# A change to a kernel

A Trainium2 kernel in Tile. Each change is traced through the code before it is run; then its result is given, and at the end why.

## The inputs

From the reference program:

~~~python
D_MODEL = 2048
BATCH = 1
SEQ = 512
DEPTH = 1
CHUNK = 64
PLE_DIM = 256
EPS = 1e-6
ATT_HEAD_DIM = 64
ATT_WIDTH = D_MODEL // 2
ATT_HEADS = ATT_WIDTH // ATT_HEAD_DIM
BAND_CHUNKS = 9
MAX_REL_DIST = 256
GLA_HEADS = 4
GLA_WIDTH = D_MODEL // 2
GLA_DV = GLA_WIDTH // GLA_HEADS
GLA_KEY_WIDTH = GLA_WIDTH // 2
GLA_DK = GLA_KEY_WIDTH // GLA_HEADS
GLA_GATE_RANK = 16
GLA_GATE_TAU = 16.0
MIX_WIDTH = ATT_WIDTH + GLA_WIDTH
IN_SPLITS = (ATT_WIDTH, ATT_WIDTH, ATT_WIDTH,
             GLA_KEY_WIDTH, GLA_KEY_WIDTH,
             GLA_WIDTH, GLA_WIDTH,
             GLA_GATE_RANK)
IN_PROJ_WIDTH = sum(IN_SPLITS)
D_FF = 5632
CONV_WIDTH = 3
kernel_name = "hybrid_chunked_attn_gla_convffn_ple"
_drawn_inputs = setup_inputs
def setup_inputs(seed: int = 0) -> dict:
    key = jax.random.key(seed)
    ks = jax.random.split(key, 20)
    f32 = jnp.float32
    def nrm(k, shape, scale):
        return jax.random.normal(k, shape, f32) * scale
    def gain(k, shape):
        return 1.0 + 0.05 * jax.random.normal(k, shape, f32)
    return {
        "x": nrm(ks[0], (BATCH, SEQ, D_MODEL), 1.0),
        "p": nrm(ks[1], (DEPTH, BATCH, SEQ, PLE_DIM), 1.0),
        "norm_mix_w": gain(ks[2], (DEPTH, D_MODEL)),
        "w_in": nrm(ks[3], (DEPTH, D_MODEL, IN_PROJ_WIDTH), D_MODEL ** -0.5),
        "att_rel_bias": nrm(ks[4], (DEPTH, ATT_HEADS, 2 * MAX_REL_DIST + 1), 0.3),
        "w_gla_gate_up": nrm(ks[5], (DEPTH, GLA_GATE_RANK, GLA_KEY_WIDTH), GLA_GATE_RANK ** -0.5),
        "b_gla_gate": nrm(ks[6], (DEPTH, GLA_KEY_WIDTH), 0.5),
        "gla_norm_w": gain(ks[7], (DEPTH, GLA_DV)),
        "w_out": nrm(ks[8], (DEPTH, MIX_WIDTH, D_MODEL), MIX_WIDTH ** -0.5),
        "norm_ffn_w": gain(ks[9], (DEPTH, D_MODEL)),
        "w_ffn_up": nrm(ks[10], (DEPTH, D_MODEL, 2 * D_FF), D_MODEL ** -0.5),
        "w_ffn_conv": nrm(ks[11], (DEPTH, CONV_WIDTH, 2 * D_FF), CONV_WIDTH ** -0.5),
        "b_ffn_conv": nrm(ks[12], (DEPTH, 2 * D_FF), 0.02),
        "w_ffn_down": nrm(ks[13], (DEPTH, D_FF, D_MODEL), D_FF ** -0.5),
        "norm_ple_w": gain(ks[14], (DEPTH, D_MODEL)),
        "w_ple_gate": nrm(ks[15], (DEPTH, D_MODEL, D_MODEL), D_MODEL ** -0.5),
        "w_ple_proj": nrm(ks[16], (DEPTH, PLE_DIM, D_MODEL), PLE_DIM ** -0.5),
        "final_norm_w": gain(ks[17], (D_MODEL,)),
    }
def setup_inputs(seed=0):
    import zlib
    import numpy as np
    out = dict(_drawn_inputs(seed))
    spreads = {}
    factors = {'gla_norm_w': 2.707, 'b_ffn_conv': 4.21, 'norm_ple_w': 21.289, 'att_rel_bias': 3.219}
    for name, (base, spread) in spreads.items():
        noise = np.random.default_rng([zlib.crc32(name.encode()), seed]).standard_normal(out[name].shape)
        drawn = base * np.exp(spread * noise) if base else spread * noise
        out[name] = __import__('jax').numpy.asarray(drawn.astype(out[name].dtype))
    for name, factor in factors.items():
        out[name] = (out[name] * factor).astype(out[name].dtype)
    return out
~~~

## The kernel

This version passes the check below. Parts that the changes do not touch are left out, as marked.

~~~python
from contextlib import ExitStack
import concourse.bass as bass
import concourse.tile as tile
from concourse import mybir
from concourse.masks import make_identity
from concourse._compat import with_exitstack
F32 = mybir.dt.float32
F32R = mybir.dt.float32r
I32 = mybir.dt.int32
AF = mybir.ActivationFunctionType
ALU = mybir.AluOpType
P = 128
T = 512
D = 2048
KD = D // P
CHUNK = 64
NCH = T // CHUNK
TT = T // P
# ... lines 19 to 37 left out
def encoder_block(ctx: ExitStack, tc: tile.TileContext, A, out):
    nc = tc.nc
    PSUM = bass.MemoryType.PSUM
    cp = ctx.enter_context(tc.tile_pool(name="const", bufs=1))
    tp = ctx.enter_context(tc.tile_pool(name="tmp", bufs=1))
    pg = ctx.enter_context(tc.tile_pool(name="pages", bufs=1))
    dp = ctx.enter_context(tc.tile_pool(name="dram", bufs=1, space=bass.MemoryType.DRAM))
    hp = ctx.enter_context(tc.tile_pool(name="h", bufs=1))
    pp_ = ctx.enter_context(tc.tile_pool(name="banks", bufs=1, space=PSUM, reuse_waits="tile"))
# ... lines 47 to 57 left out
    vec, act, ten = InOrder(nc.vector), InOrder(nc.scalar), InOrder(nc.tensor)
    syn, pool = InOrder(nc.sync), InOrder(nc.gpsimd)
    def in_order(on, loads=False):
        for e in (vec, act, ten):
            e.on = on
        syn.on = pool.on = loads
# ... lines 64 to 70 left out
    for t in range(4):
        pp_.tile([P, T], F32, tag=f"b{t}", name="unused")
    pw = pp_.tile([P, T], F32, tag="b4", name="pw")
# ... lines 74 to 77 left out
    rtok = cp.tile([P, TT], F32, name="rtok")
# ... lines 79 to 81 left out
    def use_rings(new):
# ... lines 83 to 101 left out
    def token_roots(dst):
# ... lines 103 to 134 left out
    def store_pair(xd, k, a, b, t=None):
        t = (page("x", "tp") if t is None else t).rearrange("p (o t) -> p o t", o=4)
        a0, a1, b0, b1 = a[:, 0:256], a[:, 256:512], b[:, 0:256], b[:, 256:512]
# ... lines 138 to 142 left out
        vec.tensor_tensor(ops["N1"], a0, a1, ALU.subtract)
        store("N1")
        vec.tensor_tensor(ops["T3"], b1, a1, ALU.subtract)
        store("T3")
        vec.scalar_tensor_tensor(ops["N2"], ops["N1"], -1.0, b1, ALU.mult, ALU.subtract)
# ... lines 148 to 161 left out
    def aux_bank(name):
        nbank[0] += 1
        return pp_.tile([P, T], F32, tag=aux_tags[nbank[0] % len(aux_tags)], name=name)
    class Stage:
        def __init__(self, name, units, kb, xd, weights, after, sums, edge, last=PLAIN, begin=None, begin_at=0,
                     chained=False, pace=None, late=(), single=False, ends=(None, None)):
# ... lines 168 to 197 left out
        def split(self, op, g, body=True, tails=(0, 1)):
            w = self.n[g] * 256
            t = self.x[op, g]
            raw = t[:, 1, :w]
# ... lines 202 to 313 left out
    def prep_high(i, own=None):
# ... lines 315 to 332 left out
        raw = unit.w[key]
# ... lines 334 to 337 left out
    def prep_low(p):
        if p:
            unit, key, hi, lo, raw = p
            vec.tensor_tensor(lo, raw, hi.bitcast(F32), ALU.subtract)
            used(unit, key)
    banks = [f"b{i}" for i in range(3)]
    def bank(name):
        tag = banks.pop(0)
        return tag, pp_.tile([P, T], F32, tag=tag, name=name)
    def product(unit, prod, at=None, between=None):
# ... lines 348 to 365 left out
    def collect(unit, prod):
# ... lines 367 to 376 left out
        quarter, sign = {"P1": ("C11", 1), "P2": ("C11", 1), "P6": ("C12", 1), "P5": ("C22", -1),
# ... lines 378 to 380 left out
        if quarter not in unit.have:
# ... lines 382 to 401 left out
    def squares(unit, at, c=slice(0, T)):
# ... lines 403 to 408 left out
        def add(s):
# ... lines 410 to 418 left out
    def last_quarter(nxt, col):
        def quarter(unit, name):
            m, s, h = unit.u, int(name[1]) - 1, int(name[2]) - 1
            c = slice(256 * h, 256 * h + 256)
            a0, a1, b0, b1 = (unit.o[:, i // 2, 256 * (i % 2):256 * (i % 2) + 256] for i in range(4))
            if name == "C11":
                t = page("x", "tp").rearrange("p (o t) -> p o t", o=4)
                nxt().tail[unit.last] = dict(R11=a0, R21=b0, R22=b1, N1=t[:, 0, :], T3=t[:, 1, :], N2=t[:, 2, :], T4=t[:, 3, :])
            t = nxt().tail[unit.last]
            def add():
                vec.tensor_tensor(unit.xs[:, s, c], unit.o[:, s, c], unit.xs[:, s, c], ALU.add)
            def scale():
                act.activation(unit.o[:, s, c], unit.xs[:, s, c], AF.Copy, scale=col[:, m + 8 * s:m + 8 * s + 1])
            def parts():
                if name == "C12":
                    vec.tensor_tensor(t["N1"], a0, a1, ALU.subtract)
                    vec.scalar_tensor_tensor(t["N2"], t["N1"], -1.0, b1, ALU.mult, ALU.subtract)
                    vec.tensor_tensor(t["T3"], b1, a1, ALU.subtract)
                if name == "C21":
                    vec.scalar_tensor_tensor(t["T4"], t["N2"], -1.0, b0, ALU.mult, ALU.subtract)
            agenda[now[0] + 1] += [(1, add), (2, scale)]
            agenda[now[0] + 2].append((1, parts))
        return quarter
# ... lines 442 to 448 left out
    def grow(unit):
        nc.gpsimd.dma_start(streams[1][unit.u], unit.o, accum_op=ALU.add)
# ... lines 451 to 453 left out
    held = {}
    def after_up(unit):
# ... lines 456 to 459 left out
        def tap(s, j):
# ... lines 461 to 464 left out
            else:
                d = 2 - j
                vec.scalar_tensor_tensor(c[:, d:], u[:, :T - d], cw[:, blk, j:j + 1], c[:, d:], ALU.mult, ALU.add)
# ... lines 468 to 485 left out
    def after_gate(unit):
        o, xs = unit.o, unit.xs
        return [(0, 1, lambda: vec.tensor_tensor(o, o, rb2, ALU.mult)),
                (0, 2, lambda: act.activation(o, o, AF.Sigmoid)),
                (1, 1, lambda: vec.tensor_tensor(o, o, unit.pp, ALU.mult)),
                (2, 1, lambda: vec.tensor_tensor(xs, xs, o, ALU.add)),
# ... lines 492 to 494 left out
    stages = [Stage("wo", list(range(8)), 8, mixd, blk2(A["w_out"]), after_norm(streams[1], h2d, nffn), "s3", "dma", ends=("memory", None),
                    begin=lambda u: load_x(streams[0], u), begin_at=10, chained=True)]
    order, f0, slots = [], 0, {}
    for ci, n in enumerate(CHUNKS):
        for k in range(n // 2):
            for second in range(2):
                f = f0 + k + second * n // 2
                order.append(f)
                slots[f] = (ci, k, second)
        f0 += n
    stages.append(Stage("up", order, 8, h2d, lambda f, q: A["w_up"][f + FB * (q[1] == "2"), int(q[2]) - 1], after_up,
                        "dma", "dma", ends=("memory", None), chained=True, pace=(22, 5.8), late={-FB: -1, -3: 2, -2: 6, -1: 12}))
    stages[0].quarter = last_quarter(lambda: stages[3], nffn)
    for u in stages[1].units:
        u.slot = slots[u.u]
# ... lines 510 to 533 left out
    def attend(unit):
# ... lines 535 to 540 left out
        def load_e():
            for s in range(2):
                nc.sync.dma_start(bias[0][:, s, :], A["bias"][2 * b + s])
        def mask():
            vec.memset(bias[0][0:64, :, T - CHUNK:T], NEG)
        def load_v():
            M["V"] = tile_("va", T).rearrange("p (k v) -> p k v", k=TT)
            nc.sync.dma_start(M["V"], vad[b])
# ... lines 549 to 557 left out
        def low():
            for s in range(2):
                a, z = slice(s * 64, s * 64 + 64), slice(64 - s * 64, 128 - s * 64)
                vec.scalar_tensor_tensor(M["Q", s][z], o[a, 0, :], 0.125, M["Q", s][a].bitcast(F32), ALU.mult, ALU.subtract)
                vec.tensor_tensor(M["Kl", s][a], o[a, 1, :], M["Kh", s][a].bitcast(F32), ALU.subtract)
# ... lines 563 to 575 left out
        def soft(h):
            t, at = (tile_("scb", 768) if h == 1 else tile_("sc", 1024)), 0
            for s in range(2):
                for i, qt in enumerate(TILES[h]):
                    n = P * (qt + 1)
                    sc = M["sc", s, qt] = t[:, at:at + n]
                    mx = M["mx", s, qt] = tile_("mx", 4, bufs=8)
                    at += n
                    vec.tensor_tensor_reduce(sc, M["psc", s, h][:, 256 * i:256 * i + n], bias[0][:, s, T - n:T], 1.0, -3.0e38,
                                             ALU.add, ALU.max, mx[:, 0:1])
# ... lines 586 to 606 left out
        def values(h):
            if h == 0:
                M["y"] = pp_.tile([P, T], F32, tag="b3", name="py")
            for i, qt in enumerate(TILES[h]):
                for kt in range(qt + 1):
                    for s in range(2):
                        o = (2 * i + kt) * P
                        ten.matmul(M["y"][s * 64:(s + 1) * 64, qt * P:(qt + 1) * P], M["V"][:, kt, s * 64:(s + 1) * 64],
# ... lines 615 to 620 left out
        if b % 2:
            items.append((12, 1, lambda: store_pair(mixd, b // 2, ypair[0][:, 0, :], ypair[0][:, 1, :])))
# ... lines 623 to 633 left out
            vec.tensor_tensor(unit.o, unit.o, M["on"], ALU.mult)
# ... lines 635 to 641 left out
    def front_weights(u, q):
        j = ({"1": u, "2": 8 + u}[q[1]] if u < 8 else 24 + 2 * (u - 8) + (q[1] == "2") if u < 12 else
             {"1": 20, "2": 16}[q[1]] + u - 12)
        return A["w_blk"][j, int(q[2]) - 1]
# ... lines 646 to 648 left out
    embed = Stage("pp", [0, 1, 2, 3], 8, None, lambda u, q: A["w_ple_proj"][u], lambda u: [], "dma", "dma", single=True)
    for u in embed.units:
        u.order, u.uses, u.made = ("PP",), dict(L11=1), set()
    for ci, n in enumerate(CHUNKS):
        stages.append(Stage(f"dn{ci}", list(range(8)), n // 2, gd[ci], blk2(A[f"w_dn{ci}"]),
# ... lines 654 to 656 left out
    stages.append(Stage("pg", list(range(8)), 8, h3d, blk2(A["w_ple_gate"]), after_gate, "dma", "dma", last=HALVES, ends=("memory", None),
# ... lines 658 to 660 left out
    stages[4].quarter = last_quarter(lambda: stages[7], nple)
# ... lines 662 to 667 left out
    for st in stages:
        for group in st.groups:
# ... lines 670 to 673 left out
            need = [[(u, name) for name in (NEEDS[u.sums] if u.stage is not embed else ("L11",))] for u in group]
# ... lines 675 to 678 left out
    for unit, at in ((front.units[13], 1), (front.units[14], -2)):
        place(base[unit] + at)
# ... lines 681 to 684 left out
    for st in stages[2:]:
        for at in (3, *range(16, 7 * len(st.units) - 14, 21)):
            place(base[st.units[0]] + at)
    agenda = [[] for _ in range(len(steps) + 60)]
    now = [0]
    for a, b in zip(stages[2:], stages[3:]):
        i0 = base[a.units[-1]]
        for n, p in enumerate(PLAIN):
            op = PRODUCTS[p][1]
            for g in range(2):
# ... lines 695 to 697 left out
                at = 2 * n + (11 if g else 8)
                k = 3
                if g and b.chained and op in ("R21", "T4"):
                    at, k = max(at, 15), 0 if op == "R21" else 3
                if b.chained and op == "N1":
                    at = 17 + g
                agenda[i0 + start].append((0, lambda b=b, op=op, g=g: b.load(op, g)))
                agenda[i0 + at].append((k, lambda b=b, op=op, g=g: b.split(op, g)))
    i0 = base[front.units[-1]]
    for op, loads, splits, tail in (("R11", (1, 1), ((4, 9), (4, 9)), (8, 1)), ("R21", (6, 6), ((9, 3), (9, 3)), (10, 1)),
                                    ("N2", (11, 7), ((14, 3), (10, 3)), (12, 1)), ("N1", (7, 8), ((12, 3), (13, 3)), (14, 1)),
                                    ("T3", (9, 10), ((14, 3), (15, 3)), (16, 3)), ("R22", (11, 12), ((16, 3), (17, 3)), (18, 3)),
                                    ("T4", (13, 14), ((18, 3), (19, 3)), (20, 3))):
        for g in range(2):
            agenda[i0 + loads[g]].append((0, lambda op=op, g=g: wo.load(op, g)))
            agenda[i0 + splits[g][0]].append((splits[g][1], lambda op=op, g=g: wo.split(op, g, True, (0,) if g else ())))
        agenda[i0 + tail[0]].append((tail[1], lambda op=op: wo.split(op, 1, False, (1,))))
    def embedding_load(raw):
        nc.sync.dma_start(raw.rearrange("p (k t) -> p k t", k=2), A["p"].rearrange("k p t -> p k t"))
        return raw
    def embedding_split(raw):
        t = xtile("N2", 0, "ps")
        ps_[:] = [t[:, 0], t[:, 1]]
        act.activation(ps_[0], raw, AF.Copy)
        vec.tensor_tensor(ps_[1], raw, ps_[0].bitcast(F32), ALU.subtract)
    raws = {}
    agenda[i0 + 2].append((0, lambda: raws.update(p=embedding_load(pg.tile([P, 1024], F32, tag="u0", name="pT")))))
    agenda[i0 + 6].append((1, lambda: embedding_split(raws["p"])))
    def attention_done():
        actx.close()
        late.append(ctx.enter_context(tc.tile_pool(name="late", bufs=1, side="right", reuse_waits="tile")))
        use_rings(BACK_RINGS)
        banks.append("b3")
        free.extend(("r6", "r7", "r8"))
        issue()
        nc.sync.dma_start(cw, A["conv"])
    def more_banks():
        aux_tags[:] = ["b6", "b7"]
        banks.extend(("b4", "b5"))
# ... lines 737 to 739 left out
    for u in front.units[12:]:
        agenda[base[u] + 6].append((1, lambda u=u: scale_gate(u)))
    for i, f in enumerate(sum_chores(summed[:4])):
        agenda[11 + 5 * i].append((0, f))
    for i, f in enumerate(sum_chores(summed[4:])):
        agenda[base[stages[3].units[2]] + 5 * i].append((0, f))
    agenda[base[front.units[11]] + 7 + 12].append((5, attention_done))
    agenda[base[wo.units[0]]].append((0, more_banks))
    for st in stages:
        for group in st.groups:
            for n, u in enumerate(group):
                if st.begin:
# ... lines 752 to 756 left out
                    agenda[base[u] + n + wait].append((0, lambda u=u: u.stage.begin(u)))
    EARLY = {-10: (-3, "R21", 1), -7: (-2, "N2", 0), -6: (-1, "N2", 1)}
# ... lines 759 to 770 left out
    def spare(name):
        tag = free.pop(0)
# ... lines 773 to 778 left out
    def add_gated(unit, s, c):
        o, xs = unit.o[:, s, c], unit.xs[:, s, c]
        vec.tensor_tensor(o, o, unit.pp[:, s, c], ALU.mult)
        vec.tensor_tensor(xs, xs, o, ALU.add)
# ... lines 783 to 786 left out
    for n in range(2):
        agenda[end + 2].append((0, lambda n=n: reload(n)))
    agenda[end + 7].append((0, lambda: reload(2)))
    def gate_times(u):
        o, xs = u.o[:, 0, lo_half], u.xs[:, 0, lo_half]
        vec.tensor_tensor(o, o, u.pp[:, 0, lo_half], ALU.mult)
        vec.tensor_tensor(xs, xs, o, ALU.add)
# ... lines 794 to 796 left out
    def add_square(u, s, c):
        vec.tensor_tensor(acc[:, c], acc[:, c], sq_page[u][:, s, c], ALU.add)
    for n in range(2):
        u = stages[-1].units[n - 2]
        at = end + 4 + n
        agenda[at].append((1, lambda u=u: vec.tensor_tensor(u.o[:, 0, lo_half], u.o[:, 0, lo_half], rb[:, lo_half], ALU.mult)))
        agenda[at + 1].append((2, lambda u=u: act.activation(u.o[:, 0, lo_half], u.o[:, 0, lo_half], AF.Sigmoid)))
        agenda[at + 2].append((1, lambda u=u: gate_times(u)))
        agenda[end + 9].append((2, lambda u=u: square_first(u)))
# ... lines 806 to 811 left out
    def rstd_begin(ms):
        n = ms.shape[1]
        w = tp.tile([P, 4 * TT], F32, tag="tok", name="tok", bufs=2)
        vec.tensor_scalar(w[:, 0:n], ms, 1.0 / D, EPS, ALU.mult, ALU.add)
        act.activation(w[:, n:2 * n], w[:, 0:n], AF.Sqrt)
        return w[:, :4 * n]
    def rstd_end(w):
# ... lines 819 to 821 left out
        vec.tensor_tensor(t, y, y, ALU.mult)
        vec.scalar_tensor_tensor(t, t, -0.5, a, ALU.mult, ALU.mult)
        vec.scalar_tensor_tensor(r, t, 1.5, y, ALU.add, ALU.mult)
        return r
    norm = {}
    def norm_step(i):
        if i == 11:
            norm["ms"] = mean_square(slice(0, T))
        elif i == 12:
            norm["dg"] = tp.tile([P, T], F32, tag="dg", name="dg")
            r = rstd_end(norm["w"])
            for t in range(TT):
                vec.tensor_scalar(norm["dg"][:, t * P:(t + 1) * P], ident, r[:, t:t + 1], None, ALU.mult)
        elif i == 13:
            norm["pb"] = psum_aux("pb")
            ten.matmul(norm["pb"], ones, norm["dg"], start=True, stop=True)
        elif i == 14:
            act.activation(rb, norm["pb"], AF.Copy)
# ... lines 840 to 849 stand in the diff
    def value_load(v, p, j, parts=1):
        raw = V[v]["raw"][p, j] = page("wr", f"wv{v}_{p}{j}_r")
        src = value_page(v, "L21" if p == "P7" else PRODUCTS[p][0], j)
        for i in range(parts):
            c = slice(1024 // parts * i, 1024 // parts * (i + 1))
            syn.dma_start(raw[:, c], src[:, c])
    def sum_load(v, j):
        raw = gt(f"e{j}", 1024) if v == "g" else pg.tile([P, 1024], F32, tag=SUM_TAGS[j], name=f"wva_s{j}")
        V[v]["sum"][j] = raw
        syn.dma_start(raw, value_page(v, "L21", j))
    def sum_more(v, p, j, name):
# ... lines 861 to 870 stand in the diff
                    between()
                c = slice(1024 // parts * i, 1024 // parts * (i + 1))
                act.activation(hi[:, c], raw[:, c], AF.Copy)
                vec.tensor_tensor(lo[:, c], raw[:, c], hi[:, c].bitcast(F32), ALU.subtract)
    def value_step(n):
        if n + 4 < len(vpages) and vpages[n + 4][1] in ("P1", "P2", "P4"):
            value_load(*vpages[n + 4])
        value_split(n + 2)
        for f in plan.get(n, ()):
            f()
        v, prod, j = vpages[n]
        op, b = PRODUCTS[prod][1], PRODUCTS[prod][2] if prod != "P4" else "D"
        if b not in V[v]["banks"]:
            V[v]["banks"][b] = [pp_.tile([P, T], F32, tag=f"b{t}", name=f"v{v}{b}") for t in VALUE_BANKS[v + b]]
        fresh = prod in ("P1", "P2", "P4", "P5")
        hi, lo = V[v]["tiles"].pop((prod, j))
        for i in range(2):
            k = 2 * j + i
            x = front.piece(op, k)
            wh, wl = hi[:, i * T:(i + 1) * T], lo[:, i * T:(i + 1) * T]
            for t in range(2):
                acc2 = V[v]["banks"][b][t]
# ... lines 893 to 898 left out
    def value_slot(v, quarter):
        if (v, quarter) == ("g", "C11"):
            t = gt("t9", 1024)
            return [t[:, 0:T], t[:, T:2 * T]]
        if (v, quarter) == ("a", "C11"):
            return [gt("t8"), gt("S", 768)[:, :T]]
        if (v, quarter) == ("a", "C21"):
            t = gt("t9", 1024)
            return [t[:, 0:T], t[:, T:2 * T]]
        tag = {"C12": "r6", "C22": "u1", "C21": "c0"}[quarter]
        t = pg.tile([P, 2, T], F32, tag=tag, name=f"v{v}{quarter}")
        return [t[:, 0], t[:, 1]]
    def collect_first(v, quarter, b, sign=1):
        dst = V[v]["slots"][quarter] = value_slot(v, quarter)
        for i in range(2):
            act.activation(dst[i], V[v]["banks"][b][i], AF.Copy, scale=float(sign))
    def collect_more(v, quarter, b):
        for d, a in zip(V[v]["slots"][quarter], V[v]["banks"][b]):
            vec.tensor_tensor(d, d, a, ALU.add if quarter[1] == "1" else ALU.subtract)
    def value_scale(v, quarter):
        for i, d in enumerate(V[v]["slots"][quarter]):
            t = 2 * (int(quarter[2]) - 1) + i
            act.activation(d, d, AF.Copy, scale=rtok[:, t:t + 1])
    def value_out(v, quarter, i, on):
        c, t = int(quarter[1]) - 1, 2 * (int(quarter[2]) - 1) + i
        d = V[v]["slots"][quarter][i]
        if v == "g":
# ... lines 926 to 933 stand in the diff
    nc.gpsimd.memset(shim, 0.0)
    sums, minus = shim[:, 0:2 * TT], shim[:, 16:16 + KD // 2]
    xa.append(ctx.enter_context(tc.tile_pool(name="xa", bufs=1, side="right")))
    gctx = ExitStack()
    gp = gctx.enter_context(tc.tile_pool(name="gla", bufs=1, side="right"))
    def gt(tag, cols=T, dt=F32):
        return gp.tile([P, cols], dt, tag=tag, name="g_" + tag)
    causal = gp.tile([P, P], I32, name="causal")
    nc.gpsimd.memset(causal, 1)
    nc.gpsimd.affine_select(causal, causal, pattern=[[1, P]], compare_op=ALU.is_ge, fill=0, base=0, channel_multiplier=-1)
    ones_r = gp.tile([P, P], F32R, name="ones_r")
    dec = [gp.tile([P, 4 * NCH + TT], F32, name=f"dec{h}") for h in range(4)]
    G = {}
    for tag, cols_ in (("t9", 1024), ("t8", T), ("S", 768), *((f"e{i}", 1024) for i in range(4))):
        gt(tag, cols_)
    def gate_loads():
        t = G["raw"] = gt("e2", 1024)
        pool.memset(t[96:P, 0:T], 0.0)
        for i in range(3):
            syn.dma_start(t[32 * i:32 * i + 32, 0:T], A["gate_up"])
        syn.dma_start(t[:, T:T + 256], A["w_gate"])
    def gate_weights():
        act.activation(ones_r, ones, AF.Copy)
        upr, gl = G["raw"][:, 0:T], G["raw"][:, T:T + 256]
        up2, glh, gls = (gt(tag, 1024, F32R) for tag in ("e0", "e1", "e3"))
        G.update(up2=up2, glh=glh, gls=gls)
        up2 = up2[:, 0:T]
        act.activation(up2, upr, AF.Copy)
        vec.tensor_tensor(up2[64:96], upr[64:96], up2[64:96].bitcast(F32), ALU.subtract)
        for g in (glh, gls):
            act.activation(g[:, 512:608], ident[:, 0:96], AF.Copy, scale=0.0)
        gl3 = gl.rearrange("p (k r) -> p k r", r=16)
        g3 = glh[:, :512].rearrange("p (k r) -> p k r", r=32)
        s3 = gls[:, :512].rearrange("p (k r) -> p k r", r=32)
        both = G["raw"][:, 768:896].rearrange("p (k r) -> p k r", r=16)
        vec.tensor_tensor(both, gl3[:, 0:8], gl3[:, 8:16], ALU.add)
        for dst, src in ((g3, gl3), (s3[:, 0:8], both)):
            act.activation(dst[:, :, 0:16], src, AF.Copy)
            vec.tensor_tensor(dst[:, :, 16:32], src, dst[:, :, 0:16].bitcast(F32), ALU.subtract)
        act.activation(s3[:, 8:16], g3[:, 0:8].bitcast(F32), AF.Copy, scale=-1.0)
    held_tiles = {}
    def operand(op, g):
        if (op, g) not in held_tiles:
            held_tiles[op, g] = xtile(op, g, f"in_{op}{g}")
        return held_tiles[op, g]
    def x_load(kt, c):
        syn.dma_start(xslot(kt, "")[:, c], A["x"][kt][:, c])
    def split_weighted(dst, c, src, kt):
        col = nmix[:, kt:kt + 1]
        act.activation(dst[:, 0, c], src, AF.Copy, scale=col)
        vec.scalar_tensor_tensor(dst[:, 1, c], src, col, dst[:, 0, c].bitcast(F32), ALU.mult, ALU.subtract)
# ... lines 985 to 988 left out
    def right(k, half):
        t, o = operand(("R21", "N2")[k // 4], k // 2 % 2), k % 2 * 512
# ... lines 991 to 997 left out
    def differences(k, names):
# ... lines 999 to 1001 left out
        for name in names:
            if name == "N1":
                vec.tensor_tensor(n1, n1, t3, ALU.subtract)
            elif name == "T3":
                vec.scalar_tensor_tensor(t3, b[:, 256:512], plus, t3, ALU.mult, ALU.subtract)
            elif name == "N2":
                if k == 0:
                    mixed_page.append(gt("e3", 1024))
                mixed[k] = (mixed_page[0][:, 0:T] if k == 0 else mixed_page[0][:, T:2 * T] if k == 1 else gt("t8") if k == 2 else
                            gt("S", 768)[:, 0:T] if k == 3 else acc if k == 6 else rb if k == 7 else
                            tp.tile([P, T], F32, tag="sq" if k == 4 else "dg", name="mixed"))
                vec.scalar_tensor_tensor(mixed[k][:, 256:512], b[:, 256:512], neg, n1, ALU.mult, ALU.subtract)
            else:
                vec.scalar_tensor_tensor(mixed[k][:, 0:256], b[:, 0:256], neg, mixed[k][:, 256:512], ALU.mult, ALU.subtract)
    def spread_differences(k, *names):
        t = operand(*H_TAGS[k])
        at = [("N1", "T3", "T4", "N2").index(n) for n in names]
        src = xslot(k, "") if at[0] < 2 else mixed[k]
        o, w = 512 * (at[0] // 2), min(at) % 2 * 256
        w = slice(w, w + 256 * len(at))
        c = slice(o + w.start, o + w.stop)
        act.activation(t[:, 0, c], src[:, w], AF.Copy)
        vec.tensor_tensor(t[:, 1, c], src[:, w], t[:, 0, c].bitcast(F32), ALU.subtract)
        for i, name in zip(at, names):
# ... lines 1026 to 1028 left out
    def token_load(i):
        tokens[i] = page("wr", f"tokens{i}")
        syn.dma_start(tokens[i], A["xt"][i])
    def token_square(i):
        t = tokens.pop(i)
        act.activation(t, t, AF.Square, accum_out=sums[:, i:i + 1])
    def token_store():
        pool.dma_start(rootd.rearrange("t p -> p t"), rtok)
    def token_spread():
        syn.dma_start(rb, rootd.rearrange("t p -> (t p)")[None, :].broadcast_to([P, T]))
    def gate_rank():
        plr = G["plr"] = pp_.tile([P, T], F32, tag="b4", name="plr")
        for half, terms in enumerate(((("R11", "glh", 0), ("R21", "glh", 8)), (("R22", "gls", 0), ("T3", "gls", 8)))):
            c = slice(256 * half, 256 * half + 256)
            for op, g, at in terms:
                for k in range(8):
                    w = G[g][:, 32 * (at + k):32 * (at + k) + P]
                    for i in range(2):
                        ten.matmul(plr[:, c], w, front.piece(op, k)[:, i], start=at == k == i == 0,
                                   stop=at == 8 and k == 7 and i == 1)
    def gate_low():
        lr, lf = tp.tile([P, T], F32R, tag="sq", name="lr"), tp.tile([P, T], F32, tag="dg", name="lf")[0:32]
        G["lr"] = lr
        vec.tensor_tensor(lf, G["plr"][0:32, :], rb[0:32, :], ALU.mult)
        act.activation(lr[0:32], lf, AF.Copy)
        act.activation(lr[64:96], lf, AF.Copy)
        act.activation(lr[96:P], rb[96:P], AF.Copy, scale=0.0)
        vec.tensor_tensor(lr[32:64], lf, lr[0:32].bitcast(F32), ALU.subtract)
        reset = G["reset"] = gt("t8")
        pool.memset(reset, 1.0)
# ... lines 1059 to 1065 stand in the diff
            t = gt(f"e{h}", 1024)
            e = G["e", h] = t[:, 0:T]
            G["m", h] = t[:, T:2 * T]
            act.activation(e, G["pz", h], AF.Abs, bias=bgate[:, h:h + 1])
    def gate_min(hs):
        for h in hs:
            vec.tensor_scalar(G["m", h], G["pz", h], bgate[:, h:h + 1], 0.0, ALU.add, ALU.min)
    def gate_exp(hs):
        for h in hs:
            act.activation(G["e", h], G["e", h], AF.Exp, scale=-1.0)
    def gate_ln(hs):
        for h in hs:
            act.activation(G["e", h], G["e", h], AF.Ln, bias=1.0)
    def gate_sum(hs):
        for h in hs:
            vec.tensor_tensor(G["m", h], G["m", h], G["e", h], ALU.subtract)
    def gate_scan(hs):
        for h in hs:
            vec.tensor_tensor_scan(G["e", h], G["reset"], G["m", h], 0.0, ALU.mult, ALU.add)
    def gate_decay(hs):
        for h in hs:
            e = G["e", h]
            last = e.rearrange("p (c j) -> p c j", j=CHUNK)[:, :, CHUNK - 1:CHUNK]
            act.activation(dec[h][:, 0:NCH].rearrange("p (c j) -> p c j", j=1), last, AF.Exp, scale=1.0 / TAU)
            act.activation(G["m", h], e, AF.Exp, scale=1.0 / TAU)
            act.activation(e, e, AF.Exp, scale=-1.0 / TAU)
    def gate_small(hs):
        for h in hs:
            d = dec[h]
            part = lambda i, n=NCH: d[:, i * NCH:i * NCH + n].rearrange("p (t c) -> p t c", c=2 if n == NCH else 1)
            de, to_end, pair = part(0), part(1), part(4, TT)
            vec.tensor_tensor(pair, de[:, :, 0:1], de[:, :, 1:2], ALU.mult)
            vec.tensor_copy(to_end[:, :, 0:1], pair)
            vec.tensor_copy(to_end[:, :, 1:2], de[:, :, 1:2])
    def linear(unit):
        h = unit.u - 12
        k, q = unit.o[:, 0], unit.o[:, 1]
        en, eb, d = G["e", h], G["m", h], dec[h]
# ... lines 1104 to 1108 left out
        def load_v():
            both = gt("t9", 1024)
            M["V"] = [both[:, i * T:i * T + T].rearrange("p (t v) -> p t v", t=2) for i in range(2)]
            for i in range(2):
                tc.keep_in_program_order(nc.sync.dma_start(M["V"][i], vgd[h][:, 2 * i:2 * i + 2]))
        def scale():
            vec.tensor_tensor(unit.o, unit.o, rb2, ALU.mult)
        def keys():
            vec.tensor_tensor(en, k, en, ALU.mult)
            M["kd"] = gt("t8")
# ... lines 1119 to 1123 left out
        def turn():
# ... lines 1125 to 1130 left out
            for t in range(TT):
                e0, o0 = t * P, t * P + CHUNK
                ten.matmul(pat[0:CHUNK, o0:o0 + CHUNK], k[:, e0:e0 + CHUNK], eb[:, o0:o0 + CHUNK], start=True, stop=True)
        def mask():
            vec.copy_predicated(G["attn"].rearrange("p (t j) -> p t j", j=P), causal[:, None, :].broadcast_to([P, TT, P]),
                                M["pat"].rearrange("p (t j) -> p t j", j=P))
        def turned():
            act.activation(G["kT"], M["pkt"], AF.Copy)
        def from_start():
            vec.tensor_tensor(pairs_(eb)[:, :, 1], pairs_(eb)[:, :, 1], half(0, 0), ALU.mult)
        def updates():
            two = [psum_aux("pu") for _ in range(2)]
            M["pu"] = [two[0][:, 0:256], two[0][:, 256:512], two[1][:, 0:256]]
            for t in range(TT - 1):
                ten.matmul(M["pu"][t], G["kT"][:, token(t)], M["V"][t // 2][:, t % 2], start=True, stop=True)
        def states():
            S = gt("S", 768)
            M["S"] = [None] + [S[:, 256 * t:256 * t + 256] for t in range(3)]
            vec.tensor_copy(M["S"][1], M["pu"][0])
            for t in range(1, TT - 1):
                vec.scalar_tensor_tensor(M["S"][t + 1], M["S"][t], d[:, 4 * NCH + t:4 * NCH + t + 1], M["pu"][t], ALU.mult, ALU.add)
        def outputs():
            M["po"] = [psum_aux("po") for _ in range(2)]
            for v in range(2):
                for t in range(TT):
                    c = slice(v * P, v * P + P)
                    ten.matmul(M["po"][v][:, token(t)], M["V"][t // 2][:, t % 2, c], G["attn"][:, token(t)], start=True, stop=t == 0)
                    if t > 0:
                        ten.matmul(M["po"][v][:, token(t)], M["S"][t][:, c], eb[:, token(t)], start=False, stop=True)
        def out_squares():
            M["s2"] = gt("t8")
# ... lines 1162 to 1164 left out
            else:
                o = gt(f"e{h // 2}", 1024)
# ... lines 1167 to 1172 left out
        def square_sum():
            vec.tensor_tensor(M["s2"], M["s2"], M["sq"], ALU.add)
        def square_high():
            act.activation(G["s"][:, 0], M["s2"], AF.Copy)
        def square_low():
            s = G["s"]
            vec.tensor_tensor(s[:, 1], M["s2"], s[:, 0].bitcast(F32), ALU.subtract)
        def mean():
            M["ms"] = psum_aux("msw")
            for i in range(2):
                ten.matmul(M["ms"], ones_r, G["s"][:, i], start=i == 0, stop=i == 1)
        def root_low():
            M["a"] = acc
            vec.tensor_scalar(M["a"], M["ms"], 1.0 / 256, EPS, ALU.mult, ALU.add)
# ... lines 1187 to 1190 left out
        def root_end():
# ... lines 1192 to 1194 left out
            vec.scalar_tensor_tensor(rg, t, 1.5, rg, ALU.add, ALU.mult)
# ... lines 1196 to 1204 left out
    def linear_pages():
        t = pg.tile([P, 2, T], F32, tag="r7", name="attn_kT")
        G["attn"], G["kT"] = t[:, 0], t[:, 1]
        nc.gpsimd.memset(G["attn"], 0.0)
        G["s"] = pg.tile([P, 2, T], F32R, tag="r6", name="squares")
    def at_page(n, *fs):
        plan.setdefault(n, []).extend(fs)
    def give(tag):
        free.append(tag)
# ... lines 1214 to 1218 left out
    for n, *fs in (
            (0, (left, 2), (left, 3), (x_load, 4, lo_tokens), (x_load, 5, lo_tokens)),
            (1, (x_rest, 0)), (2, (left, 4), (left, 5), (x_load, 6, lo_tokens), (x_load, 7, lo_tokens)), (3, (x_rest, 1), (weigh_left, 0)),
            (4, (x_rest, 2), (left, 6), (left, 7), (differences, 0, ("N1", "N2", "T4")), (weigh_left, 1)),
            (5, (x_rest, 3), (right, 0, 0), (right, 1, 0), (spread_differences, 0, "T4", "N2")),
            (6, (x_rest, 4), (differences, 1, ("N1", "N2", "T4")), (weigh_left, 2)),
            (7, (x_rest, 5), (right, 2, 0), (right, 3, 0), (spread_differences, 1, "T4", "N2")),
            (8, (x_rest, 6), (differences, 2, ("N1", "N2", "T4")), (weigh_left, 3)),
            (9, (x_rest, 7), (right, 4, 0), (right, 5, 0), (spread_differences, 2, "T4"), (sum_load, "g", 0)),
            (10, (right, 6, 0), (right, 7, 0), (differences, 3, ("N1", "N2")), (weigh_left, 4), (sum_load, "g", 1)),
            (11, (differences, 3, ("T4",)), (differences, 4, ("N1", "N2")), (weigh_left, 5)),
            (12, (spread_differences, 3, "T4"), (differences, 4, ("T4",)), (weigh_left, 6), (sum_load, "g", 2),
             (sum_more, "g", "P5", 0, "L22")),
            (13, (collect_first, "g", "C11", "B"), (spread_differences, 4, "T4"), (differences, 5, ("N1", "N2")), (weigh_left, 7),
             (sum_more, "g", "P5", 1, "L22")),
            (14, (differences, 5, ("T4",)), (differences, 6, ("N1",)), (sum_load, "g", 3)),
            (15, (spread_differences, 5, "T4"), (differences, 6, ("N2", "T4")), (sum_more, "g", "P5", 2, "L22")),
            (16, (spread_differences, 6, "T4"), (differences, 7, ("N1", "N2", "T4")), (token_load, 0)),
            (17, (spread_differences, 7, "T4"), (spread_differences, 2, "N2"), (spread_differences, 3, "N2"),
# ... lines 1238 to 1284 stand in the diff
    value_load("g", "P1", 0, 2)
    x_load(1, lo_tokens)
    value_load("a", "P1", 0)
    x_load(2, lo_tokens)
    x_load(3, lo_tokens)
    value_load("g", "P1", 1)
    value_split(0, 2, lambda: left(0))
    left(1)
    value_split(1)
    value_load("a", "P1", 1)
    for n in range(len(vpages)):
        if n == len(vpages) - 1:
            prep(0)
            prep(1)
        value_step(n)
    in_order(True)
    for quarter, h in (("C21", 0), ("C22", 1)):
        collect_more("a", quarter, "A")
        agenda[1 + h].append((9, lambda quarter=quarter: value_scale("a", quarter)))
# ... lines 1304 to 1309 stand in the diff
        att.append(actx.enter_context(tc.tile_pool(name="att", bufs=1, side="right", reuse_waits="tile")))
    def first_bias():
        bias.append(pg.tile([P, 2, T], F32, tag="r7", name="bias"))
        for s in range(2):
            nc.sync.dma_start(bias[0][:, s, :], A["bias"][s])
    agenda[base[front.units[4]] + 9].append((0, first_bias))
    agenda[base[front.units[4]] + 12].append((0, open_attention))
    use_rings(FRONT_RINGS)
    for i, (unit, prod) in enumerate(steps[:-4]):
        st = unit.stage
        now[0] = i
        todo = sorted(agenda[i], key=lambda x: x[0])
        for k, f in todo:
            if k == 0:
                f()
        behind = i == base[front.units[6]]
        if not behind:
            coming = prep_high(i + 2) if i < len(steps) - 5 else None
# ... lines 1328 to 1351 left out
        if st is stages[-1] and unit.last is not None:
            if prod == "P4" and unit is units[-2]:
                times_norm(unit, 1, lo_half)
        elif prod == unit.order[-1]:
# ... lines 1356 to 1360 left out
            for at, k, f in st.after(unit):
                agenda[begin + at].append((k, f))
# ... lines 1363 to 1371 left out
    def root_begin(ms):
        w = tp.tile([P, 4 * TT], F32, tag="tok", name="tok", bufs=2)
        a, y, t, r = (w[:, 2 * q:2 * q + 2] for q in range(4))
        act.activation(y, ms, AF.Sqrt, scale=1.0 / D, bias=epst)
        vec.tensor_scalar(a, ms, 1.0 / D, EPS, ALU.mult, ALU.add)
        return a, y, t, r
    def root_end(c, a, y, t, r):
# ... lines 1379 to 1381 left out
        vec.scalar_tensor_tensor(r, t, 1.5, y, ALU.add, ALU.mult)
# ... lines 1383 to 1430 left out
    product(u6, "P5")
# ... lines 1432 to 1436 left out
    collect(u6, "P5")
    product(u7, "P5")
# ... lines 1439 to 1442 left out
    collect(u7, "P5")
    product(u6, "P3", 8, lambda: ms.update(lo=sums_by_token([acc[:, lo]])))
# ... lines 1445 to 1449 left out
    collect(u6, "P3")
    product(u7, "P3", 8, lambda: rs.update(lo=spread(d0)))
# ... lines 1452 to 1454 left out
    collect(u7, "P3")
# ... lines 1456 to 1487 left out
def _layout(x, p, norm_mix_w, w_in, att_rel_bias, w_gla_gate_up, b_gla_gate, gla_norm_w,
# ... lines 1489 to 1494 left out
    a = {
        "x": c(x[0].T).reshape(KD, P, T),
        "xt": c(x[0].reshape(TT, P, 2, D // 2).transpose(0, 2, 1, 3)).reshape(2 * TT, P, D // 2),
# ... lines 1498 to 1500 left out
        "gate_up": np.concatenate([w_gla_gate_up[0], w_gla_gate_up[0]], axis=0),
# ... lines 1502 to 1505 left out
        "w_out": _blocks(w_out[0].reshape(8, 2, P, D).transpose(1, 0, 2, 3).reshape(D, D)),
# ... lines 1507 to 1519 left out
def kernel(**inputs):
# ... lines 1521 to 1525 left out
    A = {}
    for n, a in arrays.items():
        A[n] = nc.dram_tensor("in_" + n, a.shape, mybir.dt.from_np(a.dtype), kind="ExternalInput").ap()
    out = nc.dram_tensor("out_0", (KD, P, T), F32, kind="ExternalOutput").ap()
    with tile.TileContext(nc) as tc:
        encoder_block(tc, A, out)
# ... lines 1532 to 1545 left out
    return np.ascontiguousarray(y.reshape(D, T).T).reshape(1, T, D)
~~~

## The check

Each version is built for the chip and then run in the instruction-level simulator with its race detector on. The run must end, and the outputs must be finite and agree with the reference within bounds. A version can fail by a data race, a semaphore race, a deadlock, NaN or inf, wrong values, a read of memory that it has not written, or a refusal by the build. The simulator fills memory that was never written with NaN and refuses most reads of bytes that still belong to an earlier tile. Tile gives a tile its slot at its first write; tiles of one tag take their slots in the order in which the code first writes them, while other ready work may be reordered; a deadlock over slots is found when the kernel is built.

## Change 1, to the kernel above

~~~diff
--- before.py
+++ after.py
@@ -840,10 +840,10 @@
     def norm_root():
         norm["w"] = rstd_begin(norm["ms"])
     plan = {}
-    VALUE_STEPS = ("gP2", "aP2", "gP4", "gP5", "gP6", "aP4", "gP3", "gP7", "aP5", "aP6", "aP3", "aP7")
+    VALUE_STEPS = ("gP2", "aP2", "gP4", "gP5", "gP6", "gP3", "gP7", "aP4", "aP5", "aP6", "aP3", "aP7")
     VALUE_BANKS = {"gA": (0, 1), "aA": (2, 3), "gB": (4, 5), "aB": (6, 7), "gD": (4, 5), "gC": (6, 7), "aD": (4, 5), "aC": (6, 7)}
     vpages = [(v, "P1", j) for j in range(4) for v in "ga"] + [(s[0], s[1:], j) for s in VALUE_STEPS for j in range(4)]
-    V = {v: dict(raw={}, sum={}, tiles={}, banks={}, slots={}) for v in "ga"}
+    V = {v: dict(raw={}, sum={}, l22={}, tiles={}, banks={}, slots={}) for v in "ga"}
     SUM_TAGS = ("r4", "r5", "r7", "u0")
     def value_page(v, name, j):
         return A["w_v_" + v][int(name[1]) - 1, 4 * (int(name[2]) - 1) + j]
@@ -861,10 +861,18 @@
         raw = V[v]["raw"][p, j] if p == "P7" else V[v]["sum"][j]
         V[v]["raw"][p, j] = raw
         pool.dma_start(raw, value_page(v, name, j), accum_op=ALU.add)
+    def sum_right(j):
+        s = V["a"]["raw"]["P5", j] = V["a"]["sum"][j]
+        vec.tensor_tensor(s, s, V["a"]["l22"][j], ALU.add)
+    def sum_third(j):
+        r = V["a"]["raw"]["P7", j] = V["a"]["l22"].pop(j)
+        vec.tensor_tensor(r, V["a"]["sum"][j], r, ALU.subtract)
     def value_split(n, parts=1, between=None):
         if n < len(vpages):
             v, p, j = vpages[n]
             raw = V[v]["raw"].pop((p, j))
+            if (v, p) == ("a", "P4"):
+                V[v]["l22"][j] = raw
             hi, lo = V[v]["tiles"][p, j] = weight_pages(72 if n < len(vpages) - 2 else 24)
             for i in range(parts):
                 if i:
@@ -926,8 +934,7 @@
             on.dma_start(vgd[2 * c:2 * c + 2, :, t].rearrange("h p v -> p h v"), d.rearrange("p (h v) -> p h v", h=2))
         else:
             on.dma_start(vad[4 * c:4 * c + 4, :, t].rearrange("b p v -> p b v"), d.rearrange("p (b v) -> p b v", b=4))
-    def value_done(v, quarter):
-        value_scale(v, quarter)
+    def value_store(v, quarter):
         for i in range(2):
             value_out(v, quarter, i, pool)
     shim = ctx.enter_context(tc.tile_pool(name="shim", bufs=1, side="right")).tile([P, 112], F32, tag="shim", name="shim")
@@ -1059,7 +1066,7 @@
         pool.memset(reset.rearrange("p (c j) -> p c j", j=CHUNK)[:, :, 0:1], 0.0)
     def gate_up(hs):
         for h in hs:
-            pz = G["pz", h] = pp_.tile([P, T], F32, tag=("b5", "b4", "b0", "b1")[h], name="pz")
+            pz = G["pz", h] = pp_.tile([P, T], F32, tag=("b0", "b1", "b4", "b5")[h], name="pz")
             ten.matmul(pz, G["up2"][:, h * P:(h + 1) * P], G["lr"], start=True, stop=True)
     def gate_abs(hs):
         for h in hs:
@@ -1238,47 +1245,47 @@
              (sum_more, "g", "P5", 3, "L22"), (token_load, 1)),
             (18, (collect_first, "a", "C11", "B"), (spread_differences, 0, "N1"), (spread_differences, 1, "N1"), (token_load, 2),
              (token_square, 0)),
-            (19, (spread_differences, 2, "N1"), (spread_differences, 3, "N1"), (token_load, 3), (token_square, 1),
+            (19, (spread_differences, 2, "N1"), (spread_differences, 3, "N1"), (token_square, 1), (token_load, 3),
              (sum_more, "g", "P6", 0, "L11")),
-            (20, (spread_differences, 4, "N1"), (spread_differences, 5, "N1"), (token_load, 4), (token_square, 2),
-             (sum_more, "g", "P6", 1, "L11")),
+            (20, (spread_differences, 4, "N1"), (spread_differences, 5, "N1"), (collect_more, "a", "C11", "A"), (token_square, 2),
+             (token_load, 4), (sum_more, "g", "P6", 1, "L11")),
             (21, (spread_differences, 6, "N1"), (spread_differences, 7, "N1"), (spread_differences, 4, "N2"), (token_load, 5),
-             (token_square, 3), (sum_more, "g", "P6", 2, "L11")),
-            (22, (collect_more, "g", "C11", "A"), (spread_differences, 5, "N2"), (token_load, 6), (token_square, 4),
-             (sum_more, "g", "P6", 3, "L11")),
-            (23, (spread_differences, 6, "N2"), (spread_differences, 7, "N2"), (right, 7, 1), (token_load, 7), (token_square, 5),
+             (sum_more, "g", "P6", 2, "L11")),
+            (22, (spread_differences, 5, "N2"), (collect_more, "g", "C11", "A"), (token_square, 3), (sum_more, "g", "P6", 3, "L11")),
+            (23, (spread_differences, 6, "N2"), (spread_differences, 7, "N2"), (right, 7, 1), (token_square, 4), (token_load, 6),
              (sum_more, "g", "P3", 0, "L12")),
-            (24, (differences, 7, ("T3",)), (right, 6, 1), (differences, 6, ("T3",)), (token_square, 6), (sum_more, "g", "P3", 1, "L12")),
-            (25, (spread_differences, 7, "T3"), (spread_differences, 6, "T3"), (right, 0, 1), (differences, 0, ("T3",)), (token_square, 7),
-             (sum_more, "g", "P3", 2, "L12")),
-            (26, (collect_first, "g", "C21", "D", -1), (token_roots, rtok), (spread_differences, 0, "T3"), (right, 3, 1),
-             (sum_more, "g", "P3", 3, "L12")),
-            (27, (collect_more, "a", "C11", "A"), (differences, 3, ("T3",)), (token_store,)),
-            (28, (spread_differences, 3, "T3"), (right, 1, 1), (differences, 1, ("T3",)), (use_rings, {"wr": ("r3", "r0", "r1", "r2")}),
+            (24, (differences, 7, ("T3",)), (right, 0, 1), (differences, 0, ("T3",)), (token_square, 5), (token_load, 7),
+             (sum_more, "g", "P3", 1, "L12")),
+            (25, (spread_differences, 7, "T3"), (spread_differences, 0, "T3"), (right, 6, 1), (sum_more, "g", "P3", 2, "L12"),
              (value_load, "g", "P7", 0)),
-            (29, (collect_first, "g", "C22", "C", -1), (value_done, "g", "C11"), (spread_differences, 1, "T3"), (right, 2, 1),
-             (differences, 2, ("T3",)), (value_load, "g", "P7", 1)),
-            (30, (value_done, "a", "C11"), (collect_first, "g", "C12", "A"), (spread_differences, 2, "T3"), (right, 4, 1),
-             (differences, 4, ("T3",)), (token_spread,), (value_load, "g", "P7", 2), (sum_load, "a", 0)),
-            (31, (spread_differences, 4, "T3"), (right, 5, 1), (differences, 5, ("T3",)), (value_load, "g", "P7", 3),
-             (sum_more, "g", "P7", 0, "L11"), (sum_load, "a", 1)),
-            (32, (spread_differences, 5, "T3"), (gate_loads,), (sum_more, "g", "P7", 1, "L11"), (sum_load, "a", 2)),
-            (33, (sum_more, "g", "P7", 2, "L11"), (sum_load, "a", 3), (sum_more, "a", "P5", 0, "L22")),
-            (34, (collect_first, "a", "C21", "D", -1), (sum_more, "g", "P7", 3, "L11"), (sum_more, "a", "P5", 1, "L22")),
-            (35, (sum_more, "a", "P5", 2, "L22")), (36, (gate_weights,), (sum_more, "a", "P5", 3, "L22")),
-            (37, (collect_more, "g", "C12", "C")), (38, (gate_rank,), (value_done, "g", "C12")),
-            (40, (gate_low,)), (41, (collect_more, "g", "C21", "A"), (collect_more, "g", "C22", "A")),
-            (42, (gate_up, (0, 1, 2, 3)), (value_done, "g", "C21"), (value_done, "g", "C22")),
-            (44, (gate_abs, (0, 1)), (gate_min, (0, 1))), (45, (gate_abs, (2, 3)), (gate_min, (2, 3))), (46, (gate_exp, (0, 1, 2, 3))),
-            (47, (collect_first, "a", "C22", "C", -1), (gate_ln, (0, 1, 2, 3))), (48, (gate_sum, (0, 1)), (gate_scan, (0,))),
-            (49, (collect_first, "a", "C12", "A"), (gate_sum, (2, 3)), (gate_scan, (1,))), (50, (gate_scan, (2,)), (gate_decay, (0,))),
-            (51, (gate_scan, (3,)), (gate_decay, (1,))), (52, (gate_decay, (2,))), (53, (collect_more, "a", "C12", "C"), (gate_decay, (3,))),
-            (54, (value_done, "a", "C12"), (gate_small, (0, 1, 2, 3)), (linear_pages,)),
-            *((40 + j, (value_load, "a", "P7", j)) for j in range(4)),
-            *((43 + j + (j > 2), (sum_more, "a", "P7", j, "L11")) for j in range(4)),
-            *((39 + j, (sum_more, "a", "P6", j, "L11")) for j in range(4)),
-            *((43 + j, (sum_more, "a", "P3", j, "L12")) for j in range(4)),
-            *((n, (give, tag)) for n, tag in ((47, "r4"), (48, "r5"), (51, "r3"), (52, "r0"), (53, "r1"), (54, "r2")))):
+            (26, (collect_first, "g", "C21", "D", -1), (differences, 6, ("T3",)), (right, 1, 1), (token_square, 6),
+             (use_rings, {"wr": ("r3", "r2", "r0", "r1")}), (value_load, "g", "P7", 1), (sum_more, "g", "P3", 3, "L12")),
+            (27, (spread_differences, 6, "T3"), (right, 2, 1), (token_square, 7), (value_load, "g", "P7", 2), (sum_more, "g", "P7", 0, "L11")),
+            (28, (collect_first, "g", "C22", "C", -1), (right, 3, 1), (right, 4, 1), (right, 5, 1), (value_load, "g", "P7", 3),
+             (sum_more, "g", "P7", 1, "L11")),
+            (29, (token_roots, rtok), (differences, 3, ("T3",)), (differences, 1, ("T3",)), (sum_more, "g", "P7", 2, "L11")),
+            (30, (spread_differences, 3, "T3"), (spread_differences, 1, "T3"), (differences, 2, ("T3",)), (sum_more, "g", "P7", 3, "L11"),
+             (token_store,), (gate_loads,)),
+            (31, (collect_first, "g", "C12", "A"), (value_scale, "g", "C11"), (spread_differences, 2, "T3"), (differences, 4, ("T3",)),
+             (differences, 5, ("T3",)), (sum_load, "a", 0)),
+            (32, (value_scale, "a", "C11"), (spread_differences, 4, "T3"), (spread_differences, 5, "T3"), (sum_load, "a", 1)),
+            (33, (collect_more, "g", "C12", "C"), (value_store, "g", "C11"), (token_spread,), (sum_load, "a", 2)),
+            (34, (gate_weights,), (value_store, "a", "C11"), (sum_load, "a", 3)), (35, (value_scale, "g", "C12"), (sum_right, 0)),
+            (36, (gate_rank,), (value_store, "g", "C12"), (sum_right, 1)),
+            (37, (collect_more, "g", "C21", "A"), (collect_more, "g", "C22", "A"), (sum_right, 2)),
+            (38, (value_scale, "g", "C21"), (value_scale, "g", "C22"), (gate_low,), (sum_right, 3)), (39, (sum_more, "a", "P6", 0, "L11")),
+            (40, (gate_up, (0, 1)), (sum_more, "a", "P6", 1, "L11"), (value_store, "g", "C21"), (value_store, "g", "C22")),
+            (41, (collect_first, "a", "C21", "D", -1), (sum_more, "a", "P6", 2, "L11")),
+            (42, (gate_abs, (0, 1)), (gate_min, (0, 1)), (gate_up, (2, 3)), (sum_third, 0), (sum_more, "a", "P6", 3, "L11")),
+            (43, (sum_third, 1), (sum_more, "a", "P3", 0, "L12")),
+            (44, (gate_abs, (2, 3)), (gate_min, (2, 3)), (sum_third, 2), (sum_more, "a", "P3", 1, "L12")),
+            (45, (collect_first, "a", "C22", "C", -1), (sum_third, 3), (sum_more, "a", "P3", 2, "L12")),
+            (46, (gate_exp, (0, 1, 2, 3)), (sum_more, "a", "P3", 3, "L12")), (47, (gate_ln, (0, 1, 2, 3)), (gate_sum, (0,))),
+            (48, (gate_scan, (0,)), (gate_sum, (1,))), (49, (collect_first, "a", "C12", "A"), (gate_scan, (1,)), (gate_decay, (0,))),
+            (50, (gate_sum, (2, 3)), (gate_decay, (1,))), (51, (gate_scan, (2,))), (52, (gate_scan, (3,))),
+            (53, (collect_more, "a", "C12", "C"),), (54, (gate_small, (0, 1)), (value_scale, "a", "C12"), (linear_pages,)),
+            (55, (value_store, "a", "C12")),
+            *((n, (give, tag)) for n, tag in ((47, "r4"), (48, "r5"), (51, "r1"), (52, "r3"), (53, "r2"), (54, "r0")))):
         at_page(n, *(lambda f=f, a=a: f(*a) for f, *a in fs))
     in_order(True, True)
     vec.tensor_scalar(minus, nmix[:, KD // 2:], -1.0, None, ALU.mult)
@@ -1304,6 +1311,9 @@
         for i in range(2):
             agenda[3 + h].append((0, lambda quarter=quarter, i=i: value_out("a", quarter, i, nc.sync)))
     aux_tags[:] = ["b4", "b5", "b6", "b7"]
+    for h, at in ((2, 5), (3, 11)):
+        agenda[at].append((2, lambda h=h: gate_decay((h,))))
+        agenda[at + 1].append((1, lambda h=h: gate_small((h,))))
     actx = ExitStack()
     def open_attention():
         gctx.close()
~~~

### Trace

1. Hunks in order.
 - `VALUE_STEPS`: aP4 moves behind gP7. `V` gains `l22`.
 - `sum_right`, `sum_third`: new vector sums over the `SUM_TAGS` pages and the aP4 raw pages. `value_split` keeps the aP4 raw page.
 - `value_done` becomes `value_scale` plus `value_store`.
 - `gate_up`: banks become b0, b1, b4, b5.
 - Plan table: new slots for tokens, collects, gate functions, `gate_rank`, ring order r3, r2, r0, r1, and gives r1, r3, r2, r0.
 - Agenda: `gate_decay` and `gate_small` for h = 2, 3.

2. Page numbers. P1 takes 0-7, gP2 8-11, aP2 12-15, gP4 16-19, gP5 20-23, gP6 24-27, gP3 28-31, gP7 32-35, aP4 36-39, aP5 40-43, aP6 44-47, aP3 48-51, aP7 52-55. Step n loads page n+4 for P1, P2 and P4, splits page n+2, runs the plan, then issues page n's matmuls.

3. Is `l22` filled before use? aP4 pages are split at n = 34..37, which sets `V[v]["l22"][j] = raw`. `sum_right` runs at 35..38, and `sum_load` "a" at 31..34. aP5 splits at 38..41. Every entry exists first. Both new adds are F32 SBUF operands starting at partition 0, legal on the vector engine.

4. Are the values right? The sum goes L21, then +L22 (P5), then the L11 page (P6), then the L12 page (P3). The old P7 was the L21 page plus the L11 page. `sum_third` computes sum minus L22, which equals this if taken after the P6 addition and before P3's.
 - j=0: P6 add at 39, third at 42, P3 add at 43.
 - j=2: 41, 44, 45.
 - j=3: 42, 45, 46.
 The P6 splits at 42..45 each precede the P3 add of that j, and the P5 splits at 38..41 precede the P6 adds at 39..42. P3 splits at 46..49 follow the adds at 43..46. P7 splits at 50..53 follow 42..45. Closed.

5. Raw pages. After `use_rings` at 26, g P7 j=1,2,3 take r3, r2, r0, if the ring begins at its first name (its body is left out). aP4 j=0..3 then take r1, r3, r2, r0. Their last reads are the P7 splits at 50, 51, 52, 53, and the gives at 51..54 name r1, r3, r2, r0. They agree. r4 and r5 are last read by the P3 splits at 46 and 47 and are given at 47 and 48.

6. g sums in e0..e3. P5 splits 18..21 precede P6 adds 19..22; P6 splits 22..25 precede P3 adds 23..26; the P3 splits end at 29. `gate_loads` takes e2 at 30, `gate_weights` e0, e1, e3 at 34. g P7: loads 25..28, adds 27..30, splits 30..33. Closed.

7. Collects.
 - g C11 reads A at 22, before gP6 at 24; a C11 reads A at 20, before aP6 at 44.
 - g C22 reads C in the plan of 28, just before gP3's first matmul.
 - g C12 reads A at 31, before gP7, and C at 33, after gP3.
 - g C21 and C22 read A at 37, after page 35.
 - a C21 reads D at 41, after page 39. a C22 reads C at 45, between aP5 and aP3.
 - a C12 reads A at 49, after aP6, and C at 53, after page 51.
 All are correct.

8. Slots. t9 holds g C11 until the store at 33 and a C21 from 41. t8 holds a C11 until 34 and `reset` from 38. a C12 (r6) is stored at 55, although `linear_pages` calls `pg.tile(... tag="r6")` at 54. The new tile's first write is `square_high`, much later, so the store comes first. r7 is memset at 54, and its sum page was last read at 48.

9. `gate_up`. h = 0, 1 take b0, b1 at 40, after the gA collects at 37. h = 2, 3 take b4, b5 at 42, after a C21's collect at 41. But `up2` lives in e0, and at 42 `gate_abs (0, 1)` first writes a new e0 tile before `gate_up (2, 3)` reads `up2`. Is that a cycle? The Abs waits for `up2`'s last reader, a PE matmul. That matmul comes after pages up to 41, whose splits are earlier on the scalar queue, and after the a C21 collect, also earlier. Nothing on PE before it needs the Abs. The wait resolves.

10. `gate_rank` moved to 36: `plr` takes tag b4, with bufs=1. In the same step, after the plan, aP4's first matmul creates `VALUE_BANKS["aD"] = (4, 5)`, and t = 0 is b4. Before the change aD was written at 28..31 and collected at 34, so `plr` at 38 found b4 empty. Now aD's first write into b4 must wait for `plr`'s last reader, `vec.tensor_tensor(lf, G["plr"][0:32, :], rb[0:32, :], ALU.mult)` in `gate_low`, at 38.

11. Can vector reach that line with PE stopped at page 36? `in_order(True, True)` keeps vector, scalar and PE in written order. Before `gate_low` stand `value_split` of page 38 (n=36), page 39 (n=37) and page 40 (n=38). Page 36's hi and lo are unread by the stopped PE, and 37 waits behind it. So pages 36, 37, 38, 39 and 40 must hold hi/lo pairs at once: five pairs of 2 x 4096 = 8192 bytes, 40960 bytes. Ordinary running splits only two ahead and needs three pairs.

12. How many pairs exist? `weight_pages` and its rings are left out. The space hints at fewer than five: seven operand quarters in hi and lo take about 112 KiB, pages r0..r7, u0, u1, c0 44 KiB, and the gla tiles about 27 KiB. That is about 183 KiB of the roughly 208 KiB that the Trainium skill's page "SBUF — State Buffer" calls usable, before constants and scratch. Some operands may share space, so this is no exact total, but 40 KiB more does not fit it. With three or four pairs, the split of page 39 or 40 waits for page 36's matmuls, those wait for b4, b4 waits for `gate_low`, and `gate_low` is behind that split on the vector queue.

13. Remaining places. `rtok` is made at 29 after the last `token_square` at 27, stored at 30 and spread at 33, before `gate_low`. `gate_sum` and `gate_scan` precede each `gate_decay`. h = 2, 3 decay at agenda 5 and 11 and go through `gate_small` at 6 and 12, before `open_attention`, 12 steps after the base of unit 4, closes the gla pool.

14. Weighing. The sums, rings and collects are consistent. The e0 overlap in step 9 is only a wait. The b4 overlap is a certain PE stall that needs five weight pairs to end, and it becomes a cycle with fewer; the ring depth is not printed. The forecast is a slot deadlock found at build.

Verdict before the run: it deadlocks (chance of passing: 30 in 100).

### Result

The version deadlocked.

~~~text
DeadlockException: Deadlock detected!
Tile attn_kT_1546 (needed by I-1547, InstMemset from kernel.py::1215) is waiting for a slot of tag 'r7' of pool 'pages' (bufs=1); all of that tag's slots are held by wva_s2_1048.
Tile l11_1414 (needed by I-1415, InstDMACopy from kernel.py::53) is waiting for a slot of tag 'r4' of pool 'pages' (bufs=1); all of that tag's slots are held by wva_s0_1001.
Tile vaD_1185 (needed by I-1187, InstMatmult from kernel.py::53) is waiting for a slot of tag 'b4' of pool 'banks' (bufs=1); all of that tag's slots are held by plr_1117.
If the tiles on a line above must be live at the same time, raise bufs= for their tag or give some of them another tag.
  line 1540, in kernel: with tile.TileContext(nc) as tc:
~~~

## Trying a fix

Steps 10 to 12 found it: `vaD_1185` waits for b4, held by `plr_1117`; r7 and r4, held by `wva_s2_1048` and `wva_s0_1001`, are later waits. `plr` needs another bank: b6 is empty from gC's collect at 33 to aC at 40, keeping both gate steps.

~~~diff
--- before.py
+++ after.py
@@ -1045,5 +1045,5 @@
         syn.dma_start(rb, rootd.rearrange("t p -> (t p)")[None, :].broadcast_to([P, T]))
     def gate_rank():
-        plr = G["plr"] = pp_.tile([P, T], F32, tag="b4", name="plr")
+        plr = G["plr"] = pp_.tile([P, T], F32, tag="b6", name="plr")
         for half, terms in enumerate(((("R11", "glh", 0), ("R21", "glh", 8)), (("R22", "gls", 0), ("T3", "gls", 8)))):
             c = slice(256 * half, 256 * half + 256)
~~~

With `plr` in b6, aD's first matmul at page 36 finds b4 free after gD's collect at 26. `gate_low` reads `plr` at 38, before aP5 first writes b6 at page 40, so only ordinary split depth is needed. The bank count is unchanged. The remaining risk is a fault hidden behind this one: the e0 overlap at 42, or the ring order and auxiliary banks, whose lines are left out. A pass is more likely than not. Chance of passing: 77 in 100.

The patched version passed the check.

The run confirms that moving `plr` alone ends the deadlock, with every other line of the change kept; the patched version was not run on a chip. It cures the fault for the check. What it gives up is small: aC's first write to b6 at page 40 now follows `gate_low`'s read at 38. That aP5 opens aC rests on the left-out `PRODUCTS`. The number of weight pairs remains unshown.

## Why change 1 failed

A bank tag has one slot, so a new tile's first write waits for the old tile's last reader, and that reader may not stand in an ordered queue behind work that needs that write or anything queued behind it on the blocked engine. Here `value_step` runs splits and the plan before the page's matmuls. Before the change aD was collected at 34, ahead of `gate_rank` at 38, and aP4's pages had already passed. The edge through the weight pairs is an inference: `weight_pages` is left out, and the message names no weight tile of pages 36 to 40 as waiting.

On a chip. The build stops while the instructions are being ordered, so no program exists and nothing reaches a chip.

The trace in hindsight. The forecast was right. Step 10 decided it, and step 11 counted the five pairs correctly: pages 36 to 40, 40960 bytes. Step 12 has an unsound argument: "40 KiB more does not fit it". Its own 183 KiB plus the 24 KiB of the three pairs that step 11 calls ordinary is 207 KiB, already about 208 before constants and scratch, so that sum cannot separate three pairs from five. It rested on left-out sizes. Step 5's ring start also rested on left-out lines. The failing run settles that the stall does not resolve; it does not print the number of pairs. The patched version keeps the `e0` wait of step 9 and the `r6` order of step 8 and passes, so neither is a fault for the check.

To carry over. When a plan or page order is moved in an in-order schedule with one slot per bank tag, list for each bank the last reader of the old tile and the first writer of the new one, then count the weight splits queued before that reader while PE waits.
